# A change to a kernel

A Trainium2 kernel in raw Bass for eight cores. Each change is traced through the code before it is run; then its result is given, and at the end why.

## The inputs

From the reference program:

~~~python
D_MODEL = 1024
BATCH = 8
SEQ = 4096
DEPTH = 1
HEAD_DIM = 64
A_HEADS = D_MODEL // (2 * HEAD_DIM)
A_KV_HEADS = max(1, A_HEADS // 4)
A_WINDOW = 128
B_HEADS = D_MODEL // (2 * HEAD_DIM)
B_PATTERNS = ((128, 1), (512, 4), (2048, 16))
BLOCK = 128
ROPE_THETA = 10000.0
EPS = 1e-6
NEG = -1e30
A_WIDTH = A_HEADS * HEAD_DIM
A_KV_WIDTH = A_KV_HEADS * HEAD_DIM
B_WIDTH = B_HEADS * HEAD_DIM
MIX_WIDTH = A_WIDTH + B_WIDTH
IN_SPLITS = (A_WIDTH, A_KV_WIDTH, A_KV_WIDTH, A_WIDTH, B_WIDTH, B_WIDTH, B_WIDTH, B_WIDTH)
IN_WIDTH = sum(IN_SPLITS)
def setup_inputs(seed: int = 0) -> dict:
    key = jax.random.key(seed)
    ks = jax.random.split(key, 10)
    f32 = jnp.float32
    x = jax.random.normal(ks[0], (BATCH, SEQ, D_MODEL), f32)
    norm_gain = 1.0 + 0.1 * jax.random.normal(ks[1], (DEPTH, D_MODEL), f32)
    w_in = jax.random.normal(ks[2], (DEPTH, D_MODEL, IN_WIDTH), f32) * D_MODEL ** -0.5
    q_norm_a = 1.0 + 0.1 * jax.random.normal(ks[3], (DEPTH, HEAD_DIM), f32)
    k_norm_a = 1.0 + 0.1 * jax.random.normal(ks[4], (DEPTH, HEAD_DIM), f32)
    sinks_a = 0.5 * jax.random.normal(ks[5], (DEPTH, A_HEADS), f32)
    q_norm_b = 1.0 + 0.1 * jax.random.normal(ks[6], (DEPTH, HEAD_DIM), f32)
    k_norm_b = 1.0 + 0.1 * jax.random.normal(ks[7], (DEPTH, HEAD_DIM), f32)
    w_out = jax.random.normal(ks[8], (DEPTH, MIX_WIDTH, D_MODEL), f32) * MIX_WIDTH ** -0.5
    return {"x": x, "norm_gain": norm_gain, "w_in": w_in,
            "q_norm_a": q_norm_a, "k_norm_a": k_norm_a, "sinks_a": sinks_a,
            "q_norm_b": q_norm_b, "k_norm_b": k_norm_b, "w_out": w_out}
~~~

## The kernel

This version passes the check below. Parts that the changes do not touch are left out, as marked.

~~~python
import math
import numpy as np
import ml_dtypes
import concourse.bass as bass
import concourse.mybir as mybir
from collections import namedtuple
from contextlib import ExitStack
from concourse.bass_utils import run_bass_kernel_spmd
F32 = mybir.dt.float32
BF16 = mybir.dt.bfloat16
AF = mybir.ActivationFunctionType
ALU = mybir.AluOpType
S = 4096
D = 1024
E_IN = 3328
NCORES = 8
EPS = 1e-6
TB = 512
NTB = S // TB
NR, NA, NJJ = 4, 4, 32
C_QA, C_KA, C_VA, C_GA, C_QB, C_KB, C_VB, C_GB = 0, 512, 640, 768, 1280, 1792, 2304, 2816
QK = ([(C_QA + 128 * i, 0, "q", i) for i in range(4)] + [(C_KA, 1, "k", 0)]
      + [(C_QB + 128 * i, 2, "q", 4 + i) for i in range(4)]
      + [(C_KB + 128 * i, 3, "k", 1 + i) for i in range(4)])
NQK = len(QK)
GATE = [C_GA + 128 * i for i in range(4)] + [C_GB + 128 * i for i in range(4)]
WBLOCKS = [(0, 512), (512, 1024), (1280, 1792), (1792, 2304), (2304, 2816), (1024, 1280), (2816, 3328)]
def wblock(col):
    return next(i for i, (a, b) in enumerate(WBLOCKS) if a <= col < b)
V_AFTER = {2: 0, 5: 1, 8: 2, 12: 3}
GROUPS = []
for _n in range(NTB):
# ... lines 33 to 45 stand in the diff
    x = dt("x", [S, D], F32, "ExternalInput")
    w_in = dt("w_in", [D, E_IN], F32, "ExternalInput")
    w_out = dt("w_out", [D, D], F32, "ExternalInput")
    gain_pc = dt("gain_pc", [128, 8], F32, "ExternalInput")
    gvec = dt("gvec", [128, 4], F32, "ExternalInput")
    sinks_rep = dt("sinks_rep", [128, 4], F32, "ExternalInput")
# ... lines 52 to 80 stand in the diff
        w16 = sb("w16", [128, 8, E_IN], BF16)
        gain_sb = sb("gain_sb", [128, 8], F32)
# ... lines 83 to 89 stand in the diff
        junk16 = sb("junk16", [128, D], BF16)
        ss = sb("ss", [128, 32], F32)
        rstd = sb("rstd", [128, 32], F32)
        xsT = [sb(f"xsT{i}", [128, 8, TB], BF16) for i in range(2)]
        cosb = [sb(f"cosb{i}", [128, TB], F32) for i in range(2)]
        sinb = [sb(f"sinb{i}", [128, TB], F32) for i in range(2)]
        sq16 = [sb(f"sq16_{i}", [128, TB], BF16) for i in range(NCH)]
        qc16 = [sb(f"qc16_{i}", [128, TB], BF16) for i in range(NCH)]
        rinv = [sb(f"rinv{i}", [128, TB], F32) for i in range(NCH)]
        ta = [sb(f"ta{i}", [128, TB], F32) for i in range(NCH)]
        tb = [sb(f"tb{i}", [128, TB], F32) for i in range(NCH)]
        tc = [sb(f"tc{i}", [128, TB], F32) for i in range(NCH)]
# ... lines 102 to 118 stand in the diff
        s_g16, s_vb, s_va = sem("s_g16"), sem("s_vb"), sem("s_va")
        def chain(n, i):
            return n * NQK + i
        is_q = lambda k: QK[k % NQK][2] == "q"
        qs_of_slot = lambda k: sum(is_q(x) for x in range(k % NST, k + 1, NST))
        ks_upto = lambda k: sum(not is_q(x) for x in range(k + 1))
        def wait_o16_free(e, k):
            if k >= NST:
                if is_q(k - NST):
                    e.wait_ge(d_o16[k % NST], 16 * qs_of_slot(k - NST))
# ... lines 129 to 162 stand in the diff
                e.wait_ge(s_sq, k + 1)
                if k >= 2:
# ... lines 165 to 198 stand in the diff
                if k >= 1:
                    e.wait_ge(s_ss, k)
                e.activation(out=junk16[:], in_=xt[k % NXT][:], func=AF.Square, accum_out=ss[:, k:k + 1]).then_inc(s_ss, 1)
            def rms(k0, k1):
                e.wait_ge(s_ss, k1)
# ... lines 204 to 228 stand in the diff
                cs = k % NCH
                e.wait_ge(s_ms, k + 1)
                if k >= NCH:
                    e.wait_ge(s_o16, k - NCH + 1)
                e.activation(out=rinv[cs][:], in_=ms_ps[k % 2][:], func=AF.Ln, bias=EPS).then_inc(s_lnv, 1)
                e.wait_ge(s_lnv, k + 1)
                e.activation(out=rinv[cs][:], in_=rinv[cs][:], func=AF.Exp, scale=-0.5,
                             bias=(-math.log(8.0) if QK[i][2] == "q" else 0.0)).then_inc(s_rinv, 1)
            def gate(n, g, gi):
                s = gi % NST
# ... lines 239 to 273 stand in the diff
                    i = e.tensor_scalar(out=w16[:, dc, c0:c1_], in0=wst[h % NWS][:, x, 0:c1_ - c0],
                                        scalar1=gain_sb[:, dc:dc + 1], scalar2=None, op0=ALU.mult)
                i.then_inc(s_w, 1)
# ... lines 277 to 286 stand in the diff
                if i == 0:
# ... lines 288 to 297 stand in the diff
                e.wait_ge(s_rinv, k + 1)
                wait_o16_free(e, k)
                e.tensor_tensor(out=o16[k % NST][:], in0=tc[k % NCH][:], in1=rinv[k % NCH][:],
                                op=ALU.mult).then_inc(s_o16, 1)
            def copy_vb(n, g, j):
                k = n * 4 + j
# ... lines 304 to 338 stand in the diff
                c0, c1_ = WBLOCKS[h // 2]
                if h >= NWS:
                    e.wait_ge(s_w, h - NWS + 1)
                e.dma_start(out=wst[h % NWS][:, :, 0:c1_ - c0], in_=w_view[:, 4 * (h % 2):4 * (h % 2) + 4, c0:c1_]).then_inc(d_ws[h % NWS], 16)
            def add(k):
                cs = k % NCH
                e.wait_ge(s_ta, k + 1)
                e.wait_ge(s_tb, k + 1)
                if k >= NCH:
                    e.wait_ge(s_o16, k - NCH + 1)
                e.tensor_tensor(out=tc[cs][:], in0=ta[cs][:], in1=tb[cs][:], op=ALU.add).then_inc(s_tc, 1)
            def to_token_order(k):
                x = ks_upto(k) - 1
                e.wait_ge(s_o16, k + 1)
                if x >= NKP:
                    e.wait_ge(d_kp[x % NKP], 16 * (x // NKP))
                e.tensor_copy(out=kp16[x % NKP][:].rearrange("p (j a r) -> p r a j", a=NA, r=NR),
                              in_=o16[k % NST][:].rearrange("p (r a j) -> p r a j", a=NA, r=NR)).then_inc(s_kp, 1)
            e.wait_ge(d_xt[3], 64)
            for h in range(7):
                load_weights(h)
            weights_at = {3: (7, 8), 6: (9, 10), 9: (11, 12), 11: (13,)}
            for k in range(NTB * NQK):
                add(k)
# ... lines 363 to 376 stand in the diff
                for a in range(NA):
                    e.dma_start(out=xt[k % NXT][32 * a:32 * a + 32, :], in_=xv[k // 4][k % 4][a]).then_inc(d_xt[k % NXT], 16)
            def load_tables(n):
                if n >= 2:
                    e.wait_ge(s_tb, (n - 1) * NQK)
                e.dma_start(out=cosb[n % 2][:], in_=T["cosT"][:, n * TB:(n + 1) * TB]).then_inc(d_cs[n % 2], 16)
                e.dma_start(out=sinb[n % 2][:], in_=T["sinT"][:, n * TB:(n + 1) * TB]).then_inc(d_cs[n % 2], 16)
            def store_qk(n, i):
                k = chain(n, i)
                cols = slice(n * TB, (n + 1) * TB)
                if is_q(k):
                    e.wait_ge(s_o16, k + 1)
                    e.dma_start(out=T["QTs"][QK[i][3]][:, cols], in_=o16[k % NST][:]).then_inc(d_o16[k % NST], 16)
                else:
# ... lines 391 to 428 stand in the diff
                        store_gate(n, 7)
            nks = ks_upto(NTB * NQK - 1)
            for s in range(NST):
                e.wait_ge(d_o16[s], 16 * sum(is_q(x) for x in range(s, NTB * NQK, NST)))
                e.wait_ge(d_g16[s], 16 * (NTB * 8 // NST))
            for s in range(NKP):
# ... lines 435 to 440 stand in the diff
            block.vector(vector)
            block.gpsimd(gpsimd)
            block.sync(sync)
M_A1, M_B1, M_B4, M_B4F, M_B16, M_B16F = range(6)
NMASK = 6
LAG = 3
NWIN, NU = 2, 16
Job = namedtuple("Job", "u w c dil n r half mask col0 group first last")
Group = namedtuple("Group", "u w c kind n r last fin")
def make_jobs():
    jobs, groups = [], []
    for u in range(NU):
        w, c = u // 8, u % 8
        plans = []
        if c >= 4:
            for r in range(NR):
                plans.append(("res", 0, r, [(16, 0, r, h, M_B16, 0) for h in range(2)] if w else [(16, 0, r, 0, M_B16F, 0)]))
        for n in range(4 * w, 4 * w + 4):
# ... lines 459 to 462 left out
            plans.append(("tok", n, 0, work))
        for kind, n, r, work in plans:
            for i, (dil, jn, jr, half, mask, col0) in enumerate(work):
                jobs.append(Job(u, w, c, dil, jn, jr, half, mask, col0, len(groups), i == 0, i == len(work) - 1))
            fin = sum(g.kind == "tok" for g in groups)
            groups.append(Group(u, w, c, kind, n, r, len(jobs) - 1, fin))
# ... lines 469 to 472 left out
NFIN = sum(g.kind == "tok" for g in GROUPS_OUT)
UEND = [1 + max(k for k, j in enumerate(JOBS) if j.u == u) for u in range(NU)]
FEND = [4 * (u + 1) for u in range(NU)]
def attend(nc, sem, sems, T):
    with ExitStack() as c2:
        sb = lambda n, s, d: c2.enter_context(nc.sbuf_tensor(n, s, d))
        ps = lambda n, s, d: c2.enter_context(nc.psum_tensor(n, s, d))
        NP, W = 6, S // NWIN
# ... lines 481 to 483 left out
        Qc = [sb(f"Qc{i}", [128, W], BF16) for i in range(2)]
        Kc = [sb(f"Kc{i}", [128, S], BF16) for i in range(2)]
        Gc = [sb(f"Gc{i}", [128, W], BF16) for i in range(2)]
# ... lines 487 to 490 left out
        acc = [sb(f"acc{i}", [128, 2, W], F32) for i in range(2)]
        tot = [sb(f"tot{i}", [128, 2, TB], F32) for i in range(2)]
        Rt = [sb(f"Rt{i}", [128, TB], F32) for i in range(2)]
        M1 = [sb(f"M1_{i}", [128, TB], F32) for i in range(2)]
        Mx = [sb(f"Mx{i}", [128, TB], BF16) for i in range(2)]
        st_ps = [ps(f"st_ps{i}", [128, 2, 512], F32) for i in range(2)]
        ol_ps = [ps(f"ol_ps{i}", [128, 2, 512], F32) for i in range(2)]
        d_c2 = sem("d_c2")
        d_q, d_k, d_g, d_mx = sems("d_q", 2), sems("d_k", 2), sems("d_g", 2), sems("d_mx", 2)
        d_v1, d_v4, d_v16 = sems("d_v1", 2), sems("d_v4", 2), sems("d_v16", 2)
        s_sink, s_ones = sem("s_sink"), sem("s_ones")
        s_st, s_exp, s_mask, s_pv = sem("s_st"), sem("s_exp"), sem("s_mask"), sem("s_pv")
        s_read = sem("s_read")
        s_ln, s_rec, s_m1, s_mg = sem("s_ln"), sem("s_rec"), sem("s_m1"), sem("s_mg")
# ... lines 505 to 513 left out
        def tensor(e):
            def scores(k):
                J = JOBS[k]
                sl, st = J.u % 2, st_ps[k % 2]
                if k == 0 or JOBS[k - 1].u != J.u:
                    e.wait_ge(d_k[sl], 16 * sum(2 if v % 8 < 4 else 1 for v in range(sl, J.u + 1, 2)))
                    e.wait_ge(d_q[sl], 16 * (J.u // 2 + 1))
                if k >= 2:
                    e.wait_ge(s_exp, k - 1)
                tokens = lambda t: t.rearrange("p (n q j) -> p n q j", q=16, j=NJJ)
                quarter = lambda t: t.rearrange("p (n r i) -> p n r i", r=NR, i=128)
                def qk(t0, queries, col, width):
                    for h in range(2):
                        p = slice(64 * h, 64 * h + 64)
                        i = e.matmul(st[:, h, col:col + width], lhsT=Kc[sl][p, t0:t0 + 127 * J.dil + 1:J.dil],
                                     rhs=queries(Qc[sl][p, :]), start=True, stop=True)
                    return i
                nq = J.n - 4 * J.w
                if J.dil == 1:
                    def run(kb, qb, m, col):
                        return qk(TB * J.n + 128 * kb, lambda t: tokens(t)[:, nq, :, 8 * qb:8 * (qb + m)], col, 128 * m)
# ... lines 535 to 539 left out
                elif J.dil == 4:
                    def res(n, r, col):
                        return qk(TB * n + r, lambda t: quarter(t)[:, nq, r, :], col, 128)
                    if J.mask == M_B4F:
                        for r in range(NR):
# ... lines 545 to 549 left out
                else:
                    def res16(w, a, col):
                        return qk(W * w + 4 * a + J.r, lambda t: tokens(t)[:, :, 4 * J.r + a, :], col, 128)
                    if J.mask == M_B16F:
                        for a in range(NA):
# ... lines 555 to 560 left out
            def values(k):
                J = JOBS[k]
                sl, pb, ol = J.u % 2, Pb[k % NP], ol_ps[J.group % 2]
                first_of_unit = k == 0 or JOBS[k - 1].u != J.u
                e.wait_ge(s_mask, k + 1)
                if J.dil == 16 and first_of_unit:
                    e.wait_ge(d_v16[sl], 256 * sum(v % 8 >= 4 for v in range(sl, J.u + 1, 2)))
                if J.dil == 1 and J.half == 0 and J.n == 4 * J.w:
                    e.wait_ge(d_v1[sl], 16 * (J.u // 2 + 1))
                if J.dil == 4 and J.half == 0 and J.n == 4 * J.w:
                    e.wait_ge(d_v4[sl], 64 * sum(v % 8 >= 4 for v in range(sl, J.u + 1, 2)))
# ... lines 572 to 609 left out
                else:
                    def res16(w, a, col):
                        tile = heads(V16[sl][:, 4 * a + J.r, w, :])
                        return pv(tile, col, 128,
                                  lambda t: t.rearrange("p (n a j) -> p n a j", a=NA, j=NJJ)[:, :, a, :])
                    if J.mask == M_B16F:
                        for a in range(NA):
# ... lines 617 to 629 left out
        def scalar(e):
# ... lines 631 to 633 left out
            def exponentials(k):
                J = JOBS[k]
# ... lines 636 to 639 left out
            def reciprocal(g):
                G = GROUPS_OUT[g]
# ... lines 642 to 653 left out
            for k in range(NJ + LAG + 2):
# ... lines 655 to 657 left out
                if g is not None and GROUPS_OUT[g].kind == "tok" and GROUPS_OUT[g].c >= 4:
# ... lines 659 to 662 left out
        def vector(e):
            def mask(k):
                J = JOBS[k]
# ... lines 666 to 668 left out
                e.tensor_tensor(out=Pb[k % NP][:, :, J.col0:], in0=Pb[k % NP][:, :, J.col0:],
                                in1=mask_sb[:, J.mask, :, J.col0:], op=ALU.mult).then_inc(s_mask, 1)
            def keep_residues(g):
                G = GROUPS_OUT[g]
# ... lines 673 to 675 left out
                dst = acc[G.u % 2][:].rearrange("p t (n r i) -> p t n r i", r=NR, i=128)[:, :, :, G.r, :]
                src = ol_ps[g % 2][:].rearrange("p t (n i) -> p t n i", i=128)
                e.tensor_copy(out=dst, in_=src).then_inc(s_read, 1)
            def add_residues(g):
                G = GROUPS_OUT[g]
# ... lines 681 to 685 left out
                e.tensor_tensor(out=tot[f % 2][:], in0=ol_ps[g % 2][:], in1=acc[G.u % 2][:, :, TB * nq:TB * nq + TB],
                                op=ALU.add).then_inc(s_read, 1)
            def divide(g):
                G = GROUPS_OUT[g]
# ... lines 690 to 694 left out
                e.tensor_tensor(out=M1[f % 2][:], in0=num, in1=Rt[f % 2][:], op=ALU.mult).then_inc(s_m1, 1)
            for k in range(NJ + LAG + 3):
# ... lines 697 to 699 left out
                if g is not None and GROUPS_OUT[g].kind == "tok" and GROUPS_OUT[g].c >= 4:
# ... lines 701 to 705 left out
                if g is not None and GROUPS_OUT[g].kind == "res":
                    keep_residues(g)
                elif g is not None and GROUPS_OUT[g].c >= 4:
                    add_residues(g)
        def gpsimd(e):
            e.memset(ones_sb[:], 1.0).then_inc(s_ones, 1)
            for G in GROUPS_OUT:
                if G.kind == "res":
                    continue
                f, b, nq = G.fin, G.fin % 2, G.n - 4 * G.w
                e.wait_ge(s_m1, f + 1)
                e.wait_ge(d_g[G.u % 2], 16 * (G.u // 2 + 1))
                if f >= 2:
                    e.wait_ge(d_mx[b], 16 * (f // 2))
                e.tensor_tensor(out=Mx[b][:], in0=M1[b][:], in1=Gc[G.u % 2][:, TB * nq:TB * nq + TB], op=ALU.mult).then_inc(s_mg, 1)
                e.wait_ge(s_mg, f + 1)
                e.dma_start(out=T["MTs"][G.c][:, TB * G.n:TB * G.n + TB], in_=Mx[b][:]).then_inc(d_mx[b], 16)
# ... lines 723 to 728 stand in the diff
                w, c, sl = u // 8, u % 8, u % 2
                if u >= 2:
                    e.wait_ge(s_st, UEND[u - 2])
                k0 = 0 if w == 0 or c >= 4 else W - TB
                ks = slice(k0, W * (w + 1))
                if c < 4:
                    src = T["KTs"][0][64 * (c // 2):64 * (c // 2) + 64, ks]
                    e.dma_start(out=Kc[sl][0:64, ks], in_=src).then_inc(d_k[sl], 16)
                    e.dma_start(out=Kc[sl][64:128, ks], in_=src).then_inc(d_k[sl], 16)
                else:
                    e.dma_start(out=Kc[sl][:, ks], in_=T["KTs"][c - 3][:, ks]).then_inc(d_k[sl], 16)
                e.dma_start(out=Qc[sl][:], in_=T["QTs"][c][:, W * w:W * w + W]).then_inc(d_q[sl], 16)
            def load_values(u):
                w, c, sl = u // 8, u % 8, u % 2
                m = 0 if c < 4 else c - 3
                if u >= 2:
# ... lines 745 to 758 stand in the diff
                if u >= 2:
                    e.wait_ge(s_mg, FEND[u - 2])
                e.dma_start(out=Gc[u % 2][:], in_=T["GTs"][u % 8][:, W * (u // 8):W * (u // 8) + W]).then_inc(d_g[u % 2], 16)
            for u in range(NU):
                load_keys_and_queries(u)
                load_values(u)
                load_gates(u)
        with nc.Block() as block:
            block.tensor(tensor)
# ... lines 768 to 771 left out
def output(nc, sem, sems, T, wo16, d_wo):
    with ExitStack() as c3:
        sb = lambda n, s, d: c3.enter_context(nc.sbuf_tensor(n, s, d))
        NX, NT = 4, 4 * NTB
        mt = [sb(f"mt{i}", [128, 8, TB], BF16) for i in range(2)]
        x3 = [sb(f"x3_{i}", [128, D], F32) for i in range(NX)]
        o3 = [sb(f"o3_{i}", [128, D], F32) for i in range(NX)]
        op_ps = [c3.enter_context(nc.psum_tensor(f"op_ps{i}", [128, D], F32)) for i in range(3)]
        d_mt, d_x3, d_o3 = sems("d_mt", 2), sems("d_x3", NX), sems("d_o3", NX)
        s_op, s_o3 = sem("s_op"), sem("s_o3")
        def tensor(e):
            e.wait_ge(d_wo, 16)
            for k in range(NT):
# ... lines 785 to 788 left out
                for half in range(2):
                    for cc in range(8):
                        i = e.matmul(pb[:, 512 * half:512 * half + 512], lhsT=mt[n % 2][:, cc, j * 128:(j + 1) * 128],
                                     rhs=wo16[:, cc, 512 * half:512 * half + 512], start=(cc == 0), stop=(cc == 7))
# ... lines 793 to 800 left out
        def scalar(e):
            ov = T["out"].rearrange("(n j a r) d -> n r a j d", j=NJJ, a=NA, r=NR)
            for k in range(NT):
                e.wait_ge(s_o3, k + 1)
                for a in range(NA):
# ... lines 806 to 808 left out
        def sync(e):
            xv = T["x"].rearrange("(n j a r) d -> n r a j d", j=NJJ, a=NA, r=NR)
            mt_view = T["MTs"].rearrange("c p t -> p c t")
            def load_mt(n):
                if n >= 2:
                    e.wait_ge(s_op, 4 * (n - 1))
                e.dma_start(out=mt[n % 2][:], in_=mt_view[:, :, n * TB:(n + 1) * TB]).then_inc(d_mt[n % 2], 16)
            def load_x(k):
                if k >= NX:
                    e.wait_ge(s_o3, k - NX + 1)
                for a in range(NA):
                    e.dma_start(out=x3[k % NX][32 * a:32 * a + 32, :], in_=xv[k // 4][k % 4][a]).then_inc(d_x3[k % NX], 16)
            load_mt(0)
            for k in range(NX):
                load_x(k)
            for n in range(NTB):
                if n + 1 < NTB:
                    load_mt(n + 1)
                for j in range(4):
                    k = n * 4 + j
                    if k + NX < NT:
                        load_x(k + NX)
# ... lines 831 to 836 left out
def token_order():
    n, r, a, j = np.meshgrid(np.arange(NTB), np.arange(NR), np.arange(NA), np.arange(NJJ), indexing="ij")
    return (TB * n + 16 * j + 4 * a + r).reshape(-1)
def _consts():
    half = 32
    inv = (np.float32(10000.0) ** (-np.arange(half, dtype=np.float32) / np.float32(half))).astype(np.float32)
    pos = token_order().astype(np.float32)
    ang = (pos[:, None] * inv[None, :]).astype(np.float32)
    cos = np.cos(ang.astype(np.float64)).astype(np.float32)
    sin = np.sin(ang.astype(np.float64)).astype(np.float32)
    idx = np.arange(128) % 32
    cosT = np.ascontiguousarray(cos[:, idx].T)
    sinT = np.ascontiguousarray(sin[:, idx].T)
    bf = ml_dtypes.bfloat16
    tok = token_order().reshape(NTB, NR * NA, NJJ)
    runs = lambda n, b, m=1: tok[n, :, 8 * b:8 * (b + m)].reshape(-1)
    keys = lambda t0, dil=1: t0 + dil * np.arange(128)
    def seen(k, q, dil, reach):
        d = q[None, :] - k[:, None]
        return ((d >= 0) & (d <= reach * dil) & (d % dil == 0)).astype(np.float32)
    def row(reach):
        return np.concatenate([seen(keys(384), runs(1, 0), 1, reach), seen(keys(512), runs(1, 0, 2), 1, reach),
                               seen(keys(640), runs(1, 1), 1, reach)], axis=1)
    q4, q16 = tok[1].reshape(NR, -1)[0], tok[4:8, 0].reshape(-1)
    prev4, diag4 = seen(keys(0, 4), q4, 4, 128), seen(keys(512, 4), q4, 4, 128)
    prev16, diag16 = seen(keys(0, 16), q16, 16, 128), seen(keys(2048, 16), q16, 16, 128)
    tiles = {M_A1: row(127), M_B1: row(128), M_B4: np.concatenate([prev4, diag4] * 2, axis=1),
# ... lines 864 to 870 stand in the diff
    for do in range(128):
        h, d = do // 64, do % 64
        if d < 32:
            rmat[h * 64 + d + 32, do] = -1.0
# ... lines 875 to 881 stand in the diff
        _NC_CACHE["nc"] = build_nc()
    nc = _NC_CACHE["nc"]
    cst = _consts()
    f32 = lambda a: np.ascontiguousarray(np.asarray(a, dtype=np.float32))
    gain_pc = np.ascontiguousarray(f32(norm_gain).reshape(8, 128).T)
    gvec = np.stack([np.tile(f32(q_norm_a).reshape(64), 2), np.tile(f32(k_norm_a).reshape(64), 2),
                     np.tile(f32(q_norm_b).reshape(64), 2), np.tile(f32(k_norm_b).reshape(64), 2)], axis=1)
    sinks_rep = np.ascontiguousarray(np.repeat(f32(sinks_a).reshape(4, 2).T, 64, axis=0))
    common = dict(w_in=f32(w_in).reshape(D, E_IN), w_out=f32(w_out).reshape(D, D), gain_pc=gain_pc,
                  gvec=np.ascontiguousarray(gvec), sinks_rep=sinks_rep, **cst)
    in_maps = [dict(x=np.ascontiguousarray(x[i]), **common) for i in range(NCORES)]
    res = run_bass_kernel_spmd(nc, in_maps, core_ids=list(range(NCORES)))
    return np.stack([np.asarray(r["out"], dtype=np.float32) for r in res.results], axis=0)
~~~

## The check

Each version is built for the chip and then run in the instruction-level simulator with its race detector on. The run must end, and the outputs must be finite and agree with the reference within bounds. A version can fail by a data race, a semaphore race, a deadlock, NaN or inf, wrong values, a read of memory that it has not written, or a refusal by the build. The simulator fills memory that was never written with NaN and refuses most reads of bytes that still belong to an earlier tile. The race detector takes semaphore waits and drains, with what follows from them, as order. Queue order serves between TensorE's matmuls and transposes, except in the row-tile case below; on another engine it does not order a compute instruction's write after an earlier compute instruction's read, whatever the distance. It also counts as data races, when nothing orders them, two engines on one PSUM bank and 32-partition quadrant, reads included; two matmuls from different row tiles of one tiling mode into one bank and quadrant; and two Pool instructions in which different Q7 cores both read or both write the same 16 partitions, the cores being counted from each operand's start partition. A wait on an engine's compute instruction covers its earlier compute instructions. Most reads of SBUF or PSUM bytes last written under another tensor's name are refused, padding included.

## Change 1, to the kernel above

~~~diff
--- before.py
+++ after.py
@@ -33,13 +33,13 @@
     for _i in range(NQK):
         GROUPS.append((_n, "qk", _i))
         if _n and _i in V_AFTER:
-            GROUPS += [(_n, "vb", V_AFTER[_i]), (_n, "va", V_AFTER[_i])]
+            GROUPS.append((_n, "vb", V_AFTER[_i]))
     if _n == 0:
-        for _j in range(4):
-            GROUPS += [(_n, "vb", _j), (_n, "va", _j)]
+        GROUPS += [(_n, "vb", _j) for _j in range(4)]
+    GROUPS.append((_n, "va", 0))
     GROUPS += [(_n, "gate", _i) for _i in range(8)]
 NG = len(GROUPS) // NTB
-LAST_V = [0] + [3] * (NTB - 1)
+PJ_GROUPS = [_g for _g in GROUPS if _g[1] != "va"]
 def build_nc():
     nc = bass.Bass("TRN2", target_bir_lowering=False)
     dt = lambda name, shape, dtype, kind: nc.dram_tensor(name, shape, dtype, kind=kind).ap()
@@ -52,29 +52,28 @@
     cosT = dt("cosT", [128, S], F32, "ExternalInput")
     sinT = dt("sinT", [128, S], F32, "ExternalInput")
     masks = dt("masks", [NMASK, 128, 2, 512], BF16, "ExternalInput")
-    ident = dt("ident", [128, 128], BF16, "ExternalInput")
     bones = dt("bones", [128, 128], BF16, "ExternalInput")
     rmat = dt("rmat", [128, 128], BF16, "ExternalInput")
     out = dt("out", [S, D], F32, "ExternalOutput")
     QTs = dt("QTs", [8, 128, S], BF16, "Internal")
     KTs = dt("KTs", [5, 128, S], BF16, "Internal")
     GTs = dt("GTs", [8, 128, S], BF16, "Internal")
-    Vs = dt("Vs", [S, 5, 128], BF16, "Internal")
+    VAs = dt("VAs", [S, 128], BF16, "Internal")
+    VBs = dt("VBs", [S, 4, 128], BF16, "Internal")
     MTs = dt("MTs", [8, 128, S], BF16, "Internal")
     with ExitStack() as ctx:
         sem = lambda n: ctx.enter_context(nc.semaphore(n))
         sems = lambda n, k: [sem(f"{n}{i}") for i in range(k)]
-        ident_sb = ctx.enter_context(nc.sbuf_tensor("ident_sb", [128, 128], BF16))
         wo16 = ctx.enter_context(nc.sbuf_tensor("wo16", [128, 8, D], BF16))
         d_wo, d_const = sem("d_wo"), sem("d_const")
         project(nc, sem, sems, dict(x=x, w_in=w_in, w_out=w_out, gain_pc=gain_pc, gvec=gvec, cosT=cosT, sinT=sinT,
-                                    ident=ident, bones=bones, rmat=rmat, QTs=QTs, KTs=KTs, GTs=GTs, Vs=Vs),
-                ident_sb, wo16, d_wo, d_const)
+                                    bones=bones, rmat=rmat, QTs=QTs, KTs=KTs, GTs=GTs, VAs=VAs, VBs=VBs),
+                wo16, d_wo, d_const)
         attend(nc, sem, sems, dict(masks=masks, sinks_rep=sinks_rep, QTs=QTs, KTs=KTs, GTs=GTs,
-                                   Vs=Vs, MTs=MTs))
+                                   VAs=VAs, VBs=VBs, MTs=MTs))
         output(nc, sem, sems, dict(x=x, MTs=MTs, out=out), wo16, d_wo)
     return nc
-def project(nc, sem, sems, T, ident_sb, wo16, d_wo, d_const):
+def project(nc, sem, sems, T, wo16, d_wo, d_const):
     with ExitStack() as c1:
         sb = lambda n, s, d: c1.enter_context(nc.sbuf_tensor(n, s, d))
         ps = lambda n, s, d: c1.enter_context(nc.psum_tensor(n, s, d))
@@ -83,7 +82,7 @@
         gv = sb("gv", [128, 4], F32)
         bones_sb = sb("bones_sb", [128, 128], BF16)
         rmat_sb = sb("rmat_sb", [128, 128], BF16)
-        NXT, NCH, NST, NPJ, NWS, NKP = 4, 4, 4, 3, 3, 2
+        NXT, NCH, NST, NPJ, NWS, NKP = 4, 5, 4, 4, 3, 2
         wst = [sb(f"wst{i}", [128, 4, 512], F32) for i in range(NWS)]
         xt = [sb(f"xt{i}", [128, D], F32) for i in range(NXT)]
         xs16 = [sb(f"xs16_{i}", [128, D], BF16) for i in range(4)]
@@ -102,17 +101,18 @@
         o16 = [sb(f"o16_{i}", [128, TB], BF16) for i in range(NST)]
         kp16 = [sb(f"kp16_{i}", [128, TB], BF16) for i in range(NKP)]
         g16 = [sb(f"g16_{i}", [128, TB], BF16) for i in range(NST)]
-        vst = [sb(f"vst{i}", [128, 5, 128], BF16) for i in range(2)]
-        tr_ps = ps("tr_ps", [128, 8, 128], BF16)
+        vst = [sb(f"vst{i}", [128, 4, 128], BF16) for i in range(2)]
+        vast = sb("vast", [128, 4, 128], BF16)
         pj_ps = [ps(f"pj_ps{i}", [128, TB], F32) for i in range(NPJ)]
         ms_ps = [ps(f"ms_ps{i}", [128, TB], F32) for i in range(2)]
-        rot_ps = [ps(f"rot_ps{i}", [128, TB], F32) for i in range(2)]
+        rot_ps = ps("rot_ps", [128, TB], F32)
+        va_ps = ps("va_ps", [128, 4, 128], F32)
         d_ws = sems("d_ws", NWS)
         d_xt, d_cs = sems("d_xt", NXT), sems("d_cs", 2)
         d_o16, d_kp, d_g16, d_vst = sems("d_o16", NST), sems("d_kp", NKP), sems("d_g16", NST), sems("d_vst", 2)
+        d_vast, d_xsT = sem("d_vast"), sems("d_xsT", 2)
         s_w = sem("s_w")
         s_ss, s_ln, s_rs, s_xs16 = sem("s_ss"), sem("s_lnss"), sem("s_rstd"), sem("s_xs16")
-        s_tr, s_xsT = sem("s_tr"), sem("s_xsT")
         s_pj, s_ms, s_rot = sem("s_pj"), sem("s_ms"), sem("s_rot")
         s_sq, s_qc, s_lnv, s_rinv = sem("s_sq"), sem("s_qc"), sem("s_lnv"), sem("s_rinv")
         s_ta, s_tb, s_tc, s_o16, s_kp = sem("s_ta"), sem("s_tb"), sem("s_tc"), sem("s_o16"), sem("s_kp")
@@ -129,34 +129,28 @@
                 else:
                     e.wait_ge(s_kp, ks_upto(k - NST))
         def wait_pj_free(e, g):
-            if g < NPJ:
+            x = PJ_GROUPS.index(GROUPS[g])
+            if x < NPJ:
                 return
-            n, kind, i = GROUPS[g - NPJ]
+            n, kind, i = PJ_GROUPS[x - NPJ]
             if kind == "qk":
                 e.wait_ge(s_ta, chain(n, i) + 1)
             elif kind == "vb":
                 e.wait_ge(s_vb, n * 4 + i + 1)
-            elif kind == "va":
-                e.wait_ge(s_va, n * 4 + i + 1)
             else:
                 e.wait_ge(s_g16, n * 8 + i + 1)
+        def pj(g):
+            return pj_ps[PJ_GROUPS.index(GROUPS[g]) % NPJ]
+        def wait_xsT(e, n):
+            e.wait_ge(d_xsT[n % 2], 64 * (n // 2 + 1))
         def tensor(e):
-            def transposes(k):
-                e.wait_ge(s_xs16, k + 1)
-                if k == 0:
-                    e.wait_ge(d_const, 5 * 16)
-                if k >= 1:
-                    e.wait_ge(s_xsT, k)
-                for c in range(8):
-                    i = e.transpose(out=tr_ps[:, c, :], in_=xs16[k % 4][:, c * 128:(c + 1) * 128], identity=ident_sb[:])
-                i.then_inc(s_tr, 1)
             def project_fm(n, g, col):
                 wait_pj_free(e, g)
-                e.wait_ge(s_xsT, 4 * n + 4)
+                wait_xsT(e, n)
                 if n == 0:
                     e.wait_ge(s_w, 2 * wblock(col) + 2)
                 for dc in range(8):
-                    i = e.matmul(pj_ps[g % NPJ][:], lhsT=w16[:, dc, col:col + 128], rhs=xsT[n % 2][:, dc, :],
+                    i = e.matmul(pj(g)[:], lhsT=w16[:, dc, col:col + 128], rhs=xsT[n % 2][:, dc, :],
                                  start=(dc == 0), stop=(dc == 7))
                 i.then_inc(s_pj, 1)
             def norm_and_rotate(k):
@@ -165,34 +159,36 @@
                     e.wait_ge(s_lnv, k - 1)
                 e.matmul(ms_ps[k % 2][:], lhsT=bones_sb[:], rhs=sq16[k % NCH][:], start=True, stop=True).then_inc(s_ms, 1)
                 e.wait_ge(s_qc, k + 1)
-                if k >= 2:
-                    e.wait_ge(s_tb, k - 1)
-                e.matmul(rot_ps[k % 2][:], lhsT=rmat_sb[:], rhs=qc16[k % NCH][:], start=True, stop=True).then_inc(s_rot, 1)
-            def project_v(n, g, j, col, w):
+                if k >= 1:
+                    e.wait_ge(s_tb, k)
+                e.matmul(rot_ps[:], lhsT=rmat_sb[:], rhs=qc16[k % NCH][:], start=True, stop=True).then_inc(s_rot, 1)
+            def project_vb(n, g, j):
                 wait_pj_free(e, g)
                 if n == 0:
-                    e.wait_ge(s_w, 2 * wblock(col) + 2)
+                    e.wait_ge(s_w, 2 * wblock(C_VB) + 2)
                 for dc in range(8):
-                    i = e.matmul(pj_ps[g % NPJ][:, 0:w], lhsT=xsT[n % 2][:, dc, j * 128:(j + 1) * 128],
-                                 rhs=w16[:, dc, col:col + w], start=(dc == 0), stop=(dc == 7))
+                    i = e.matmul(pj(g)[:], lhsT=xsT[n % 2][:, dc, j * 128:(j + 1) * 128], rhs=w16[:, dc, C_VB:C_VB + 512],
+                                 start=(dc == 0), stop=(dc == 7))
                 i.then_inc(s_pj, 1)
-            for j in range(4):
-                transposes(j)
+            def project_va(n):
+                if n >= 1:
+                    e.wait_ge(s_va, n)
+                for j in range(4):
+                    for dc in range(8):
+                        i = e.matmul(va_ps[:, j, :], lhsT=xsT[n % 2][:, dc, j * 128:(j + 1) * 128],
+                                     rhs=w16[:, dc, C_VA:C_VA + 128], start=(dc == 0), stop=(dc == 7))
+                i.then_inc(s_pj, 1)
             for g, (n, kind, i) in enumerate(GROUPS):
                 if kind == "qk":
                     project_fm(n, g, QK[i][0])
-                    if i >= 1:
-                        norm_and_rotate(chain(n, i - 1))
                 elif kind == "vb":
-                    project_v(n, g, i, C_VB, 512)
+                    project_vb(n, g, i)
                 elif kind == "va":
-                    project_v(n, g, i, C_VA, 128)
-                    if i == LAST_V[n]:
-                        norm_and_rotate(chain(n, NQK - 1))
+                    project_va(n)
                 else:
                     project_fm(n, g, GATE[i])
-                    if n + 1 < NTB and i < 4:
-                        transposes(4 * (n + 1) + i)
+                if g and GROUPS[g - 1][1] == "qk":
+                    norm_and_rotate(chain(n, GROUPS[g - 1][2]))
         def scalar(e):
             def squares(k):
                 e.wait_ge(d_xt[k % NXT], 64 * (k // NXT + 1))
@@ -204,25 +200,19 @@
                 e.activation(out=rstd[:, k0:k1], in_=ss[:, k0:k1], func=AF.Ln, scale=1.0 / D, bias=EPS).then_inc(s_ln, k1 - k0)
                 e.wait_ge(s_ln, k1)
                 e.activation(out=rstd[:, k0:k1], in_=rstd[:, k0:k1], func=AF.Exp, scale=-0.5).then_inc(s_rs, k1 - k0)
-            def evict_xT(k):
-                e.wait_ge(s_tr, k + 1)
-                n, j = k // 4, k % 4
-                if n >= 2 and j == 0:
-                    e.wait_ge(s_pj, (n - 1) * NG)
-                e.activation(out=xsT[n % 2][:, :, j * 128:(j + 1) * 128], in_=tr_ps[:], func=AF.Copy).then_inc(s_xsT, 1)
             def square_and_copy(n, g, i):
                 k = chain(n, i)
                 cs = k % NCH
                 e.wait_ge(s_pj, g + 1)
                 if k == 0:
-                    e.wait_ge(d_const, 5 * 16)
+                    e.wait_ge(d_const, 4 * 16)
                 if k >= NCH:
                     e.wait_ge(s_ms, k - NCH + 1)
-                e.activation(out=sq16[cs][:], in_=pj_ps[g % NPJ][:], func=AF.Square).then_inc(s_sq, 1)
+                e.activation(out=sq16[cs][:], in_=pj(g)[:], func=AF.Square).then_inc(s_sq, 1)
                 if k >= NCH:
                     e.wait_ge(s_rot, k - NCH + 1)
                 gc = QK[i][1]
-                e.activation(out=qc16[cs][:], in_=pj_ps[g % NPJ][:], func=AF.Identity,
+                e.activation(out=qc16[cs][:], in_=pj(g)[:], func=AF.Identity,
                              scale=gv[:, gc:gc + 1]).then_inc(s_qc, 1)
             def inverse_norm(n, i):
                 k = chain(n, i)
@@ -239,35 +229,31 @@
                 e.wait_ge(s_pj, g + 1)
                 if n * 8 + gi >= NST:
                     e.wait_ge(d_g16[s], 16 * ((n * 8 + gi) // NST))
-                e.activation(out=g16[s][:], in_=pj_ps[g % NPJ][:], func=AF.Silu).then_inc(s_g16, 1)
+                e.activation(out=g16[s][:], in_=pj(g)[:], func=AF.Silu).then_inc(s_g16, 1)
             for j in range(4):
                 squares(j)
                 rms(j, j + 1)
-            for j in range(4):
-                evict_xT(j)
             for j in range(4, 8):
                 squares(j)
             for g, (n, kind, i) in enumerate(GROUPS):
                 if kind == "qk":
                     if i == 0 and n + 1 < NTB:
                         rms(4 * (n + 1), 4 * (n + 2))
-                    square_and_copy(n, g, i)
                     if i >= 2:
                         inverse_norm(n, i - 2)
+                    square_and_copy(n, g, i)
                 elif kind == "gate":
                     if i == 0:
                         inverse_norm(n, NQK - 2)
                         inverse_norm(n, NQK - 1)
                     gate(n, g, i)
-                    if n + 1 < NTB and i < 4:
-                        evict_xT(4 * (n + 1) + i)
                     if n + 2 < NTB and i >= 4:
                         squares(4 * (n + 2) + i - 4)
         def vector(e):
             def scale_weights(h):
                 c0, c1_ = WBLOCKS[h // 2]
                 if h == 0:
-                    e.wait_ge(d_const, 5 * 16)
+                    e.wait_ge(d_const, 4 * 16)
                 e.wait_ge(d_ws[h % NWS], 16 * (h // NWS + 1))
                 for x in range(4):
                     dc = 4 * (h % 2) + x
@@ -277,10 +263,10 @@
             def scale_x(k):
                 e.wait_ge(s_rs, k + 1)
                 if k >= 4:
-                    e.wait_ge(s_tr, k - 3)
+                    e.wait_ge(d_xsT[(k // 4 - 1) % 2], 64 * ((k // 4 - 1) // 2 + 1))
                 e.tensor_scalar(out=xs16[k % 4][:], in0=xt[k % NXT][:], scalar1=rstd[:, k:k + 1], scalar2=None,
                                 op0=ALU.mult).then_inc(s_xs16, 1)
-            def rotate(n, g, i):
+            def rotate_cos(n, g, i):
                 k = chain(n, i)
                 cs, gc = k % NCH, QK[i][1]
                 e.wait_ge(s_qc, k + 1)
@@ -288,10 +274,14 @@
                     e.wait_ge(d_cs[n % 2], 32 * (n // 2 + 1))
                 if k >= NCH:
                     e.wait_ge(s_tc, k - NCH + 1)
-                e.scalar_tensor_tensor(out=ta[cs][:], in0=pj_ps[g % NPJ][:], scalar=gv[:, gc:gc + 1], in1=cosb[n % 2][:],
+                e.scalar_tensor_tensor(out=ta[cs][:], in0=pj(g)[:], scalar=gv[:, gc:gc + 1], in1=cosb[n % 2][:],
                                        op0=ALU.mult, op1=ALU.mult).then_inc(s_ta, 1)
+            def rotate_sin(n, i):
+                k = chain(n, i)
                 e.wait_ge(s_rot, k + 1)
-                e.tensor_tensor(out=tb[cs][:], in0=rot_ps[k % 2][:], in1=sinb[n % 2][:], op=ALU.mult).then_inc(s_tb, 1)
+                if k >= NCH:
+                    e.wait_ge(s_tc, k - NCH + 1)
+                e.tensor_tensor(out=tb[k % NCH][:], in0=rot_ps[:], in1=sinb[n % 2][:], op=ALU.mult).then_inc(s_tb, 1)
             def normalise(n, i):
                 k = chain(n, i)
                 e.wait_ge(s_tc, k + 1)
@@ -304,35 +294,37 @@
                 e.wait_ge(s_pj, g + 1)
                 if k >= 2:
                     e.wait_ge(d_vst[k % 2], 16 * (k // 2))
-                e.tensor_copy(out=vst[k % 2][:, 1:5, :], in_=pj_ps[g % NPJ][:].rearrange("p (m e) -> p m e", m=4)).then_inc(s_vb, 1)
-            def copy_va(n, g, j):
+                e.tensor_copy(out=vst[k % 2][:], in_=pj(g)[:].rearrange("p (m e) -> p m e", m=4)).then_inc(s_vb, 1)
+            def copy_va(n, g):
                 e.wait_ge(s_pj, g + 1)
-                e.tensor_copy(out=vst[j % 2][:, 0, :], in_=pj_ps[g % NPJ][:, 0:128]).then_inc(s_va, 1)
+                if n >= 1:
+                    e.wait_ge(d_vast, 16 * n)
+                e.tensor_copy(out=vast[:], in_=va_ps[:]).then_inc(s_va, 1)
             for j in range(4):
                 scale_x(j)
             for h in range(4):
                 scale_weights(h)
             weights_at = {3: (4, 5), 6: (6, 7), 9: (8, 9), 11: (10, 11, 12, 13)}
             for g, (n, kind, i) in enumerate(GROUPS):
+                after_chunk = g and GROUPS[g - 1][1] == "qk"
+                if kind == "vb":
+                    copy_vb(n, g, i)
+                if after_chunk:
+                    rotate_sin(n, GROUPS[g - 1][2])
                 if kind == "qk":
-                    if i < NQK - 1:
-                        rotate(n, g, i)
-                    if i >= 2:
-                        normalise(n, i - 2)
+                    rotate_cos(n, g, i)
+                    if i >= 3:
+                        normalise(n, i - 3)
                     if n == 0:
                         for h in weights_at.get(i, ()):
                             scale_weights(h)
                     if n + 1 < NTB and i in (1, 3, 5, 7):
                         scale_x(4 * (n + 1) + i // 2)
-                elif kind == "vb":
-                    copy_vb(n, g, i)
                 elif kind == "va":
-                    copy_va(n, g, i)
-                    if i == LAST_V[n]:
-                        rotate(n, GROUPS.index((n, "qk", NQK - 1)), NQK - 1)
-                        normalise(n, NQK - 2)
-                elif i == 0:
-                    normalise(n, NQK - 1)
+                    copy_va(n, g)
+                elif kind == "gate" and i == 0:
+                    for x in range(NQK - 3, NQK):
+                        normalise(n, x)
         def gpsimd(e):
             w_view = T["w_in"].rearrange("(c p) e -> p c e", p=128)
             def load_weights(h):
@@ -363,14 +355,15 @@
                 for h in weights_at.get(k, ()):
                     load_weights(h)
                 i = k % NQK
-                for x in range(k - 3, k + 1) if i == NQK - 1 else (k - 3,):
-                    if i >= 3 and not is_q(x):
+                for x in range(k - 4, k + 1) if i == NQK - 1 else (k - 4,):
+                    if i >= 4 and not is_q(x):
                         to_token_order(x)
                 if k == NQK:
                     e.dma_start(out=wo16[:], in_=T["w_out"].rearrange("(c p) e -> p c e", p=128)).then_inc(d_wo, 16)
         def sync(e):
             xv = T["x"].rearrange("(n j a r) d -> n r a j d", j=NJJ, a=NA, r=NR)
-            vv = T["Vs"].rearrange("(n j a r) m e -> n r a j m e", j=NJJ, a=NA, r=NR)
+            vbv = T["VBs"].rearrange("(n j a r) m e -> n r a j m e", j=NJJ, a=NA, r=NR)
+            vav = T["VAs"].rearrange("(n j a r) e -> n a j r e", j=NJJ, a=NA, r=NR)
             def load_x(k):
                 if k >= NXT:
                     e.wait_ge(s_xs16, k - NXT + 1)
@@ -391,38 +384,49 @@
                     x = ks_upto(k) - 1
                     e.wait_ge(s_kp, x + 1)
                     e.dma_start(out=T["KTs"][QK[i][3]][:, cols], in_=kp16[x % NKP][:]).then_inc(d_kp[x % NKP], 16)
-            def store_v(n, j):
+            def store_vb(n, j):
                 k = n * 4 + j
                 e.wait_ge(s_vb, k + 1)
-                e.wait_ge(s_va, k + 1)
-                e.dma_start(out=vv[n][j], in_=vst[k % 2][:]).then_inc(d_vst[k % 2], 16)
+                e.dma_start(out=vbv[n][j], in_=vst[k % 2][:]).then_inc(d_vst[k % 2], 16)
+            def store_va(n):
+                e.wait_ge(s_va, n + 1)
+                e.dma_start(out=vav[n], in_=vast[:]).then_inc(d_vast, 16)
+            def turn_x(k):
+                n, j = k // 4, k % 4
+                e.wait_ge(s_xs16, k + 1)
+                if n >= 2 and j == 0:
+                    e.wait_ge(s_pj, (n - 1) * NG)
+                e.dma_start_transpose(out=xsT[n % 2][:, :, j * 128:(j + 1) * 128], in_=xs16[k % 4][:]).then_inc(d_xsT[n % 2], 16)
             def store_gate(n, gi):
                 s = gi % NST
                 e.wait_ge(s_g16, n * 8 + gi + 1)
                 e.dma_start(out=T["GTs"][gi][:, n * TB:(n + 1) * TB], in_=g16[s][:]).then_inc(d_g16[s], 16)
             for k in range(4):
                 load_x(k)
-            for dst, src in ((ident_sb, "ident"), (gain_sb, "gain_pc"), (gv, "gvec"), (bones_sb, "bones"), (rmat_sb, "rmat")):
+            for dst, src in ((gain_sb, "gain_pc"), (gv, "gvec"), (bones_sb, "bones"), (rmat_sb, "rmat")):
                 e.dma_start(out=dst[:], in_=T[src]).then_inc(d_const, 16)
             load_tables(0)
-            for k in range(4, 8):
-                load_x(k)
+            for k in range(4):
+                turn_x(k)
+                load_x(4 + k)
             for n, kind, i in GROUPS:
                 if kind == "qk":
                     if i == 0 and n + 1 < NTB:
                         load_tables(n + 1)
-                    if i >= 4:
-                        store_qk(n, i - 4)
-                    if n + 2 < NTB and i in (3, 5, 7, 9):
-                        load_x(4 * (n + 2) + (i - 3) // 2)
+                    if i >= 5:
+                        store_qk(n, i - 5)
+                    if n + 1 < NTB and i in (3, 5, 7, 9):
+                        turn_x(4 * (n + 1) + (i - 3) // 2)
+                        if n + 2 < NTB:
+                            load_x(4 * (n + 2) + (i - 3) // 2)
+                elif kind == "vb":
+                    store_vb(n, i)
                 elif kind == "va":
-                    store_v(n, i)
+                    store_va(n)
                 elif kind == "gate":
                     if i == 0:
-                        for x in range(NQK - 4, NQK - 1):
+                        for x in range(NQK - 5, NQK):
                             store_qk(n, x)
-                    if i == 1:
-                        store_qk(n, NQK - 1)
                     if i >= 1:
                         store_gate(n, i - 1)
                     if i == 7:
@@ -435,6 +439,7 @@
                 e.wait_ge(d_kp[s], 16 * ((nks - s + NKP - 1) // NKP))
             for s in range(2):
                 e.wait_ge(d_vst[s], 16 * NTB * 2)
+            e.wait_ge(d_vast, 16 * NTB)
         with nc.Block() as block:
             block.tensor(tensor)
             block.scalar(scalar)
@@ -723,6 +728,7 @@
             for b in range(2):
                 e.wait_ge(d_mx[b], 16 * (NFIN // 2))
         def sync(e):
+            v_rows = lambda m: T["VBs"][:, m - 1, :] if m else T["VAs"]
             e.dma_start(out=mask_sb[:], in_=T["masks"].rearrange("m p h f -> p m h f")).then_inc(d_c2, 16)
             e.dma_start(out=sinkb[:], in_=T["sinks_rep"]).then_inc(d_c2, 16)
             def load_keys_and_queries(u):
@@ -745,14 +751,14 @@
                     e.wait_ge(s_pv, UEND[u - 2])
                 t1, n1 = (W * w - 128, 17) if w else (0, 16)
                 if c >= 4:
-                    keys = T["Vs"][0:W * (w + 1), m, :].rearrange("(b i r) e -> r i b e", i=128, r=16)
+                    keys = v_rows(m)[0:W * (w + 1), :].rearrange("(b i r) e -> r i b e", i=128, r=16)
                     for r in range(16):
                         e.dma_start(out=V16[sl][:, r, 0:w + 1, :], in_=keys[r]).then_inc(d_v16[sl], 16)
                 e.dma_start(out=V1[sl][:, 17 - n1:, :],
-                            in_=T["Vs"][t1:W * (w + 1), m, :].rearrange("(b i) e -> i b e", i=128)).then_inc(d_v1[sl], 16)
+                            in_=v_rows(m)[t1:W * (w + 1), :].rearrange("(b i) e -> i b e", i=128)).then_inc(d_v1[sl], 16)
                 if c >= 4:
                     t4, n4 = (W - TB, 5) if w else (0, 4)
-                    keys = T["Vs"][t4:W * (w + 1), m, :].rearrange("(b i r) e -> r i b e", i=128, r=4)
+                    keys = v_rows(m)[t4:W * (w + 1), :].rearrange("(b i r) e -> r i b e", i=128, r=4)
                     for r in range(4):
                         e.dma_start(out=V4[sl][:, r, 5 - n4:, :], in_=keys[r]).then_inc(d_v4[sl], 16)
             def load_gates(u):
@@ -864,7 +870,6 @@
              M_B4F: np.concatenate([diag4] * 4, axis=1), M_B16: np.concatenate([prev16, diag16] * 2, axis=1),
              M_B16F: np.concatenate([diag16] * 4, axis=1)}
     masks = np.stack([np.stack([tiles[i], tiles[i]], axis=1) for i in range(NMASK)]).astype(bf)
-    ident = np.eye(128, dtype=np.float32).astype(bf)
     head = np.arange(128) // 64
     bones = ((head[:, None] == head[None, :]).astype(np.float32) / 64.0).astype(bf)
     rmat = np.zeros((128, 128), np.float32)
@@ -875,7 +880,7 @@
         else:
             rmat[h * 64 + d - 32, do] = 1.0
     rmat = rmat.astype(bf)
-    return dict(cosT=cosT, sinT=sinT, masks=masks, ident=ident, bones=bones, rmat=rmat)
+    return dict(cosT=cosT, sinT=sinT, masks=masks, bones=bones, rmat=rmat)
 def kernel(x, norm_gain, w_in, q_norm_a, k_norm_a, sinks_a, q_norm_b, k_norm_b, w_out):
     x = np.asarray(x, dtype=np.float32)
     if "nc" not in _NC_CACHE:
~~~

### Trace

1. The hunks, in order.
 - GROUPS: one "va" group per block; PJ_GROUPS added.
 - DRAM: Vs splits into VAs and VBs; ident goes.
 - Buffers: NCH 4→5, NPJ 3→4, vst narrowed, vast, va_ps, single rot_ps, d_vast, d_xsT.
 - Tensor: PE transposes go, along with their d_const, s_xs16 and s_xsT waits; project_vb and project_va; norm_and_rotate one group later.
 - Scalar: evict_xT removed; inverse_norm before square_and_copy.
 - Vector: rotate splits into rotate_cos and rotate_sin; normalise lags 3.
 - Pool: token order lags 4.
 - Sync: turn_x, store_vb, store_va, shifted stores.
 - attend: v_rows. Host: ident dropped.

2. Group counts. Block 0 has 13 qk + 4 vb + 1 va + 8 gate = 26, and so do the others, so NG = 26. Each group increments s_pj once; project_va does so after j = 3 only. "s_pj >= g + 1" keeps its meaning.

3. Space. SBUF per partition in KiB: wo16 16, w16 52, wst 24, xt 16, xs16 8, junk16 2, xsT 16, cosb and sinb 8, chain buffers 5 × 10 = 50, o16 4, kp16 2, g16 4, vst 2, vast 1, which is 205 KiB = 209,920 bytes. The small ones (gain 32, gv 16, bones 256, rmat 256, ss 128, rstd 128) add 816, giving 210,736. The Trainium skill's SBUF page puts the usable part at about 208 KiB = 212,992, so it fits. PSUM: 4 pj + 2 ms + 1 rot + 1 va = 8 banks, exactly full.

4. Do four accumulation groups in the va_ps bank destroy one another? Each j finishes dc = 7 before the next start=True. The Trainium skill's PSUM page says the first matmul clears bits and not data, so finished columns stay. Rewriting waits for "s_va, n", which follows copy_va.

5. Removed waits. Tensor no longer waits on d_const, yet bones_sb and rmat_sb are read after s_sq >= 1, which scalar raises after d_const >= 64; four loads give 64. project_va names no s_w, but block 0's project_vb already waited for s_w >= 10, beyond the 4 that C_VA needs.

6. turn_x. Each block raises d_xsT[n % 2] by 4 × 16 = 64, and wait_xsT asks for 64 * (n // 2 + 1). Block 2 may only start after s_pj >= 26, when block 0's reads are over, so no later increment can fill an earlier wait. Operands are bf16 in SBUF, 128 partitions, on a HWDGE queue, and the only transposing stream, which meets the Trainium skill's DMA constraints. scale_x(4) waits for d_xsT[0] >= 64 before rewriting xs16.

7. Ring reuse with NCH = 5. ta and tb wait for s_tc >= k - 4, tc and rinv for s_o16 >= k - 4, sq16 for s_ms, qc16 for s_rot: each covers the reader of chunk k - 5. rot_ps is rewritten after s_tb >= k, so chunk k - 1 has been read. pj banks: PJ_GROUPS x - 4, if a "qk" group, is released by s_ta, which follows both scalar reads through s_qc; a "vb" group is released by s_vb and a "gate" group by s_g16.

8. Values. vast holds partition 32a + j, second index r; vav[n] is (a, j, r, e), so rows agree. m = 1..4 reads VBs columns 0..3, m = 0 reads VAs; both are fully written and awaited (d_vst 256, d_vast 128) at the end.

9. Moving the sine half: does any vector wait now sit between rotate_cos(k) and rotate_sin(k) and depend on the latter? On vector, step qk i runs rotate_sin(i-1), rotate_cos(i), normalise(i-3), then in block 0 "for h in weights_at.get(i, ()): scale_weights(h)". The table is still "3: (4, 5), 6: (6, 7), 9: (8, 9), 11: (10, 11, 12, 13)". On Pool, add(k) runs, then "load_weights(h)" by "3: (7, 8), 6: (9, 10), 9: (11, 12), 11: (13,)".

10. Early trips. Vector i = 3 scales 4 and 5, loaded up front. At i = 6 it needs 7, loaded after add(3), whose s_tb >= 4 comes from rotate_sin(3) in vector step 4: done. At i = 9 it needs 9, loaded after add(6), needing rotate_sin(6) in step 7: done. At i = 11, piece 10 also came after add(6); pieces 11 and 12 come after add(9), needing rotate_sin(9) in step 10, and s_w >= 9 and 10, reached in step 9. These proceed.

11. Piece 13 at i = 11. Its wait is "d_ws[h % NWS], 16 * (h // NWS + 1)" = d_ws[1] >= 80. Slot 1 carries h = 1, 4, 7, 10, 13, so 80 needs the load of 13 itself. Pool issues that load at k = 11, only after add(11), and add(11) has "e.wait_ge(s_tb, k + 1)", s_tb >= 12. The twelfth s_tb increment is rotate_sin(11). Vector issues that under after_chunk in the step of qk 12, behind scale_weights(13).

12. Can anything else release it? s_tb is incremented in rotate_sin alone; step 11 itself runs rotate_sin(10), leaving s_tb = 11. d_ws[1] stands at 64. Vector waits for Pool's load, Pool waits for vector's sine product. Before the change, rotate(11) gave both ta and tb ahead of the weights in step 11, so the same tables were satisfied. The cycle stands in block 0 on every schedule.

13. Other order at the tail: token order of chunk 11 needs chunk 9's kp16 slot stored; sync's gate-0 stores of 8 then 9 precede that need, and normalise(12) needs chunk 8's store, also earlier. No second cycle appears there.

14. Weighing. Buffers, banks, counts and value layouts close. The single fault is the circular wait among scale_weights(13), load_weights(13), add(11) and rotate_sin(11). It is certain and comes before any output, so the run should be found stuck, with vector on d_ws[1] and Pool on s_tb.

Verdict before the run: it deadlocks (chance of passing: 3 in 100).

### Result

The version deadlocked.

~~~text
DeadlockException: Deadlock detected!
simulate(): machine quiescent with 5 timeline(s) still parked — deadlock:
  Core 0: DVE waits for PL, PL waits for DVE.
  Core 0: DVE is stuck at I-4454 (EventSemaphore, just before kernel.py:260): d_ws1 (Sem103) is 64 and must be >= 80. PL I-5662 (DMACopy, kernel.py:334) would add 16, but comes 4 instructions after I-5658, where PL is stuck.
  Core 0: PL is stuck at I-5658 (EventSemaphore, just before kernel.py:341): s_tb (Sem139) is 11 and must be >= 12. DVE I-4461 (TensorTensor, kernel.py:284) would add 1, but comes 7 instructions after I-4454, where DVE is stuck; 92 more instructions would add to it.
  Core 0: PE is stuck at I-268 (EventSemaphore, just before kernel.py:164): s_tb (Sem139) is 11 and must be >= 12. DVE I-4461 (TensorTensor, kernel.py:284) would add 1, but comes 7 instructions after I-4454, where DVE is stuck; 92 more instructions would add to it.
  Core 0: SP is stuck at I-6246 (EventSemaphore, just before kernel.py:390): s_vb (Sem144) is 0 and must be >= 1. DVE I-4470 (TensorCopy, kernel.py:297) would add 1, but comes 16 instructions after I-4454, where DVE is stuck; 31 more instructions would add to it.
  Core 0: ACT is stuck at I-3080 (EventSemaphore, just before kernel.py:232): s_pj (Sem131) is 14 and must be >= 19. PE I-279 (Matmult, kernel.py:170) would add 1, but comes 11 instructions after I-268, where PE is stuck; 193 more instructions would add to it.
~~~

## Trying a fix

Step 11 found it: DVE needs `d_ws1` at 80, Pool needs `s_tb` at 12 in `add(11)` before its load, and DVE's `rotate_sin(11)` comes later. Scaling piece 13 must follow `rotate_sin(11)`; moving it to step 12 keeps Pool's loads and the split rotation.

~~~diff
--- before.py
+++ after.py
@@ -305,5 +305,5 @@
             for h in range(4):
                 scale_weights(h)
-            weights_at = {3: (4, 5), 6: (6, 7), 9: (8, 9), 11: (10, 11, 12, 13)}
+            weights_at = {3: (4, 5), 6: (6, 7), 9: (8, 9), 11: (10, 11, 12), 12: (13,)}
             for g, (n, kind, i) in enumerate(GROUPS):
                 after_chunk = g and GROUPS[g - 1][1] == "qk"
~~~

Vector step 12 first runs `rotate_sin(11)`, which lets `add(11)` and the load of piece 13 finish. That load needs only `s_w` at 11, reached in step 11. Tensor asks for `s_w` at 14 only from gate 4, after step 12. No buffer or count changes. The remaining risk is a second fault after this point, in the tail stores, the later transposes or the values; the waits traced there close. Chance of passing: 88 in 100.

The patched version passed the check.

The pass confirms that scaling piece 13 in step 12 closes the cycle and that no second fault follows in the simulator; the patched version was not run on a chip. The patch cures the fault. It gives up only the place of that scaling, one step later. Pool's table could be mended instead, with the load of piece 13 after `add(10)`, where `s_w` reaches 11 in vector step 11; that was not run.

## Why change 1 failed

The rule comes from the code: an instruction behind a wait on its own queue cannot satisfy that wait. Before the change, `rotate(n, g, i)` gave both products of chunk 11 ahead of that step's weights, and this order alone made the two tables fit each other. A chip would hang too, since the semaphores and queues are those of the program (not run).

The trace in hindsight. Steps 9 to 12 decided it, and steps 11 and 12 together have the message's numbers. "norm_and_rotate one group later" in step 1 holds only as one group after its chunk: between consecutive qk groups the call stays where it was, and where a V group follows the chunk it moves earlier. The run reached the simulator, so the build accepted the SBUF sum of step 3 (210,736 bytes) and its eight PSUM banks. The pass of the patched version shows no second cycle at the tail, as step 13 held, and bears out in the simulator the row order of step 8 and the transpose counts of step 6.

To carry over. When half of an operation moves to a later group on its queue, list every wait that now stands ahead of it, and check whether the instruction that must satisfy such a wait first needs the moved half, directly or through other engines. Here that included the block 0 weight loads keyed to the same step numbers.
